# A change to a kernel

A Trainium2 kernel in raw Bass. Each change is traced through the code before it is run; then its result is given, and at the end why.

## The inputs

From the reference program:

~~~python
D_MODEL = 2048
BATCH = 1
SEQ = 256
DEPTH = 1
N_HEADS_MLA = 8
Q_LORA_RANK = 512
KV_LORA_RANK = 512
QK_NOPE_DIM = 128
QK_ROPE_DIM = 64
QK_HEAD_DIM = QK_NOPE_DIM + QK_ROPE_DIM
V_HEAD_DIM = 128
MLA_WIDTH = N_HEADS_MLA * V_HEAD_DIM
N_HEADS_SB = 8
SB_HEAD_DIM = 128
SB_WIDTH = N_HEADS_SB * SB_HEAD_DIM
D_FF = -(-8 * D_MODEL // (3 * 256)) * 256
D_IN = Q_LORA_RANK + KV_LORA_RANK + QK_ROPE_DIM + 3 * SB_WIDTH + 2 * D_MODEL
Q_BLOCK = 128
ROPE_THETA = 10000.0
EPS = 1e-6
D_MIX = D_MODEL
SSD_WIDTH = D_MIX // 2
ATT_WIDTH = D_MIX - SSD_WIDTH
SSD_HEAD_DIM = 64
SSD_HEADS = SSD_WIDTH // SSD_HEAD_DIM
SSD_GROUPS = 2
SSD_STATE = 128
SSD_CHUNK = 128
CONV_WIDTH = 4
CONV_CH = SSD_WIDTH + 2 * SSD_GROUPS * SSD_STATE
ATT_HEAD_DIM = 64
ATT_HEADS = ATT_WIDTH // ATT_HEAD_DIM
ATT_KV_HEADS = 4
ATT_GROUP = ATT_HEADS // ATT_KV_HEADS
KV_WIDTH = ATT_KV_HEADS * ATT_HEAD_DIM
CMP_BLOCK = 32
CMP_STRIDE = 16
CMP_HIDDEN = 256
SEL_BLOCK = 64
N_SELECT = 16
WINDOW = 512
def setup_inputs(seed=0):
    out = dict(first_inputs(seed))
    for name, value in second_inputs(seed + 1).items():
        if name != "x":
            out[name + "_2"] = value
    return out
def setup_inputs(seed=0):
    import zlib
    import numpy as np
    out = dict(_drawn_inputs(seed))
    spreads = {}
    factors = {'g_norm1': 5.475,
     'g_norm2': 3.36,
     'g_q_latent': 8.0,
     'g_kv_latent': 8.0,
     'g_q_head': 8.0,
     'g_k_head': 8.0,
     'conv_b_2': 48.924,
     'cmp_pe_k_2': 64.0,
     'cmp_pe_v_2': 22.94,
     'attn_norm_w_2': 8.0,
     'd_skip_2': 64.0,
     'ssd_norm_w_2': 27.791,
     'cmp_w1_k_2': 8.0,
     'cmp_w2_k_2': 8.0,
     'cmp_w1_v_2': 3.764,
     'cmp_w2_v_2': 2.865,
     'ffn_norm_w_2': 8.0}
    for name, (base, spread) in spreads.items():
        noise = np.random.default_rng([zlib.crc32(name.encode()), seed]).standard_normal(out[name].shape)
        drawn = base * np.exp(spread * noise) if base else spread * noise
        out[name] = jnp.asarray(drawn.astype(out[name].dtype))
    for name, factor in factors.items():
        out[name] = (out[name] * factor).astype(out[name].dtype)
    return out
~~~

## The kernel

This version passes the check below. Parts that the changes do not touch are left out, as marked.

~~~python
import numpy as np
import concourse.bass as bass
from concourse import mybir
F32 = mybir.dt.float32
F32R = mybir.dt.float32r
BF16 = mybir.dt.bfloat16
I32 = mybir.dt.int32
ALU = mybir.AluOpType
ACT = mybir.ActivationFunctionType
AX_X = mybir.AxisListType.X
P = 128
SEQ = 256
T = SEQ // P
D = 2048
KD = D // P
CW = 512
RAW, HI, LO = 4, 4, 2
ADA, ADA_K = 4, 2
# ... lines 19 to 23 left out
        self.sp = self.pe = self.act = self.dve = lambda eng, u, s: None
# ... lines 25 to 31 left out
class Gemm:
    def __init__(self, at, weights, k, n, lhs, cols=None, peeled=PEELED, k0=0):
        self.turn = None
        self.needs = None
        self.first_done = None
        self.beside = Beside()
        self.weights, self.n, self.lhs, self.k0 = weights, n, lhs, k0
        self.peeled = peeled
        self.S = k // 2
        self.col = cols or (lambda u: (CW * u, 2 * CW))
        self.w, self.c = at["w"], at["c"]
        at["w"] += n * self.S
        at["c"] += n
        self.hook_at = min(4, 3 * self.S // 4)
        assert self.S % 2 == 0 or n <= 2 * peeled
    def slots(self, u, j):
        for s in range(self.S):
            yield s, Count(self.w + u * self.S + s, 2 * self.S, j)
class Count:
    def __init__(self, first, per=0, j=None):
        self.first, self.per, self.j = first, per, j
    def __add__(self, n):
        return Count(self.first + n, self.per, self.j)
    def __sub__(self, n):
        return self + -n
    def __mod__(self, n):
        assert self.j is None or self.per % n == 0
        return self.first % n
    def times(self, n, of=1):
        assert self.j is None or self.per % of == 0
        return Count(self.first // of * n, self.per // of * n, self.j)
    @property
    def above_zero(self):
        assert self.j is None or self.first + self.per * PEELED > 0
        return self.j is not None or self.first > 0
    @property
    def value(self):
        return self.first if self.j is None else self.first + self.per * self.j
# ... lines 70 to 109 left out
def program(nc, A, out):
# ... lines 111 to 113 left out
    def place(name, at, shape, dt=F32):
# ... lines 115 to 121 left out
    XT = 57344
# ... lines 123 to 130 left out
    SM = 94208
    cols = place("cols", SM, [P])
# ... lines 133 to 161 left out
    ps = [nc.alloc_psum_tensor(f"ps{i}", [P, CW], F32) for i in range(8)]
# ... lines 163 to 175 left out
    raw_used, hi_ready, w_used = sem("raw_used"), sem("hi_ready"), sem("w_used")
    evac_done = sem("evac_done")
    ada_even, ada_block, ada_summed, ada_taken = (sem(f"ada_{n}") for n in ("even", "block", "summed", "taken"))
    turn_filled, turn_scaled = sem("turn_filled"), sem("turn_scaled")
    turn_hi, turn_lo = sem("turn_hi"), sem("turn_lo")
    start = sem("start_loaded")
    def wview(name):
        return A[name].rearrange("o (c p) n -> p (o c) n", p=P)
    at = dict(w=0, c=0)
    lhs_x = lambda part, k, t: (xt_lo if part else xt_hi)[:, k, t * P:(t + 1) * P]
    lhs_y = lambda part, k, t: (yt_lo if part else yt_hi)[:, k, t * P:(t + 1) * P]
    g_in = [Gemm(at, wview("w_in"), n, 16, lhs_x, peeled=8, k0=k0) for k0, n in ((0, 4), (4, 6), (10, 6))]
# ... lines 188 to 235 left out
    class Ada:
# ... lines 237 to 248 left out
        def load(self, sp, n=1):
            for v in range(self.loads, self.loads + n):
# ... lines 251 to 254 left out
                sp.dma_start(self.tile(v), wview("w_ada")[:, ADA_K * s:ADA_K * (s + 1), col:col + width]
                             ).then_inc(ada_first[v] if v < 2 * self.per else ada_loaded[v % ADA], 16)
            self.loads += n
        def multiply(self, dve, n=1):
            for v in range(self.slots, self.slots + n):
                b, s = divmod(v, self.per)
                width = self.blocks[b][1]
                rows = self.tile(v)
                if v < 2 * self.per:
                    dve.wait_ge(ada_first[v], 16)
                else:
                    dve.wait_ge(ada_loaded[v % ADA], 16 * ((v - 2 * self.per) // ADA) + 16)
                for k, part in enumerate((acc[:, b % 2, 0:width], acc_odd[:, 0:width])):
                    weight = ccol[:, ADA_K * s + k:ADA_K * s + k + 1]
                    if v >= 1:
                        dve.wait_ge((ada_even, ada_used)[k], v)
                    if s == 0:
                        if k == 0 and b > 1:
                            dve.wait_ge(ada_summed, b - 1)
                        if k == 1 and b > 0:
                            dve.wait_ge(ada_block, b)
                        ins = dve.tensor_scalar(part, rows[:, k, :], weight, None, ALU.mult)
                    else:
                        ins = dve.scalar_tensor_tensor(part, rows[:, k, :], weight, part, ALU.mult, ALU.add)
                    ins.then_inc((ada_even, ada_used)[k], 1)
                if s == self.per - 1:
                    dve.wait_ge(ada_used, v + 1)
                    part = acc[:, b % 2, 0:width]
                    dve.tensor_tensor(part, part, acc_odd[:, 0:width], ALU.add).then_inc(ada_block, 1)
            self.slots += n
# ... lines 285 to 306 left out
    ada = Ada()
    def sync_gemm(sp, g):
        def chunk(u, j, before):
            for s, w in g.slots(u, j):
                if j is None:
                    g.beside.sp(sp, u, s)
                if (w + (1 - RAW)).above_zero:
                    sp.wait_ge(raw_used, (w + (1 - RAW)).value)
                first, step = g.col(u)
                k = g.k0 + 2 * s
                src = halves(g, u)[:, k:k + 2, bass.ds(Count(first, step, j).value, CW)]
                sp.dma_start(raw[:, w % RAW, :, :], src).then_inc(loaded[w % RAW], 16)
        in_pairs(sp, g, chunk)
    def weights_high(act, w):
        act.wait_ge(loaded[w % RAW], (w.times(16, RAW) + 16).value)
        if (w + (1 - HI)).above_zero:
            act.wait_ge(w_used, (w + (1 - HI)).value)
        act.activation(w_hi[:, w % HI, :, :], raw[:, w % RAW, :, :], ACT.Copy).then_inc(hi_ready, 1)
    def weights_low(dve, w):
        dve.wait_ge(hi_ready, (w + 1).value)
        if (w + (1 - LO)).above_zero:
            dve.wait_ge(w_used, (w + (1 - LO)).value)
        dve.tensor_tensor(w_lo[:, w % LO, :, :], raw[:, w % RAW, :, :], w_hi[:, w % HI, :, :].bitcast(F32),
                          ALU.subtract).then_inc(raw_used, 1)
    def scalar_gemm(act, g, evac, carried=None, ahead=0):
        def hook(u, j):
            if evac:
                act.wait_ge(w_used, Count(g.w + (u + 1) * g.S, 2 * g.S, j).value)
                evac(Count(g.c + u, 2, j), u, j)
        def chunk(u, j, before):
            for s, w in g.slots(u, j):
                if s == g.hook_at and before and g.S != 2:
                    hook(u - 1, j)
                if g.turn and not before:
                    g.turn.high(act, s)
                if before or s >= ahead:
                    weights_high(act, w)
                if j is None:
                    if carried and not before and s == min(3, g.S - 1):
                        carried()
                    g.beside.act(act, u, s)
            if g.S == 2 and before:
                hook(u - 1, j)
        in_pairs(act, g, chunk)
        return lambda: hook(g.n - 1, None)
    def vector_gemm(dve, g, evac=None, carried=None, ahead=0):
        def hook(u, j):
            if evac:
                dve.wait_ge(w_used, Count(g.w + (u + 1) * g.S, 2 * g.S, j).value)
                evac(Count(g.c + u, 2, j), u, j)
        def chunk(u, j, before):
            for s, w in g.slots(u, j):
                if s == g.hook_at and before and g.S != 2:
                    hook(u - 1, j)
                if g.turn and not before:
                    if s == 0:
                        g.turn.scaled(dve, 0)
                    if s + 1 < g.S:
                        g.turn.scaled(dve, s + 1)
                    g.turn.low(dve, s)
                if before or s >= ahead:
                    weights_low(dve, w)
                if j is None:
                    if carried and not before and s == min(2, g.S - 1):
                        carried()
                    g.beside.dve(dve, u, s)
            if g.S == 2 and before:
                hook(u - 1, j)
        in_pairs(dve, g, chunk)
        return lambda: hook(g.n - 1, None)
    def tensor_gemm(pe, g, middle=None):
        def by_tokens(c, u, w):
            for t in range(T):
# ... lines 380 to 382 left out
                for s in (g.S - 2, g.S - 1):
# ... lines 384 to 395 left out
                    if t == 1:
                        mm.then_inc(w_used, 1)
# ... lines 398 to 400 left out
        def chunk(u, j, before):
# ... lines 402 to 405 left out
            for s, w in g.slots(u, j):
# ... lines 407 to 428 left out
                mm.then_inc(w_used, 1)
# ... lines 430 to 433 left out
    def keep_busy(pe, n, bank):
        for _ in range(n):
            pe.matmul(bank[:, :], ident16[:, :], ident16[:, None, :].broadcast_to([P, 4, P]), start=True, stop=True)
    turns = dict(n=0, split=0, low=0)
    class Turn:
# ... lines 439 to 445 left out
        def fill(self, pe, v):
            n = self.at + v
            if max(n - 2, self.at) > 0:
                pe.wait_ge(turn_scaled, max(n - 2, self.at))
            if self.after:
                self.after(pe, v)
            for k in range(2):
                for t in range(T):
                    mm = pe.transpose(ps_turn[n % 3][:, k * SEQ + t * P:k * SEQ + (t + 1) * P],
                                      self.src(2 * v + k, t), ident)
            mm.then_inc(turn_filled, 1)
        def ready(self, pe, v):
            if self.bias:
                pe.wait_ge(turn_lo, self.at_low + v + 1)
            else:
                pe.wait_ge(turn_scaled, self.at + v + 1)
        def scaled(self, dve, v):
# ... lines 463 to 472 left out
            last.then_inc(turn_scaled, 1)
        def low(self, dve, v):
# ... lines 475 to 483 left out
            elif self.scale is None:
                dve.tensor_tensor(self.lo[:, pair, :].rearrange("p a b -> p (a b)"), bank[:, :],
                                  self.hi[:, pair, :].rearrange("p a b -> p (a b)").bitcast(F32),
                                  ALU.subtract).then_inc(turn_scaled, 1)
            else:
# ... lines 489 to 492 left out
                last.then_inc(turn_scaled, 1)
        def high(self, act, v):
            n, pair = self.at + v, slice(2 * v, 2 * v + 2)
            bank = ps_turn[n % 3]
            if self.bias:
                act.wait_ge(turn_scaled, n + 1)
# ... lines 499 to 521 left out
    class Plain:
# ... lines 523 to 525 left out
        def tensor(self, pe):
            for v, (ins, _) in enumerate(self.units):
                n = self.at + v
                pe.wait_ge(turn_scaled, n - 2)
# ... lines 530 to 533 left out
        def vector(self, dve):
            for v, (_, copy) in enumerate(self.units):
                n = self.at + v
                dve.wait_ge(turn_filled, n + 1)
                copy(ps_turn[n % 3]).then_inc(turn_scaled, 1)
# ... lines 539 to 541 left out
    class Units:
# ... lines 543 to 545 left out
        def fill(self, pe, v):
            n = self.at + v
            pe.wait_ge(turn_scaled, n - 2)
            self.units[v][0](pe, ps_turn[n % 3]).then_inc(turn_filled, 1)
        def take(self, dve, v):
            n = self.at + v
            dve.wait_ge(turn_filled, n + 1)
            self.units[v][1](dve, ps_turn[n % 3]).then_inc(turn_scaled, 1)
# ... lines 554 to 612 left out
    BL = 3 * P
    H = 8
# ... lines 615 to 617 left out
    zs = place("zs", XT + 16384, [H, BL])
# ... lines 619 to 624 left out
    lat = [(place(f"lat{L}_hi", hi, [4, SEQ], F32R), place(f"lat{L}_lo", lo, [4, SEQ], F32R))
# ... lines 626 to 629 left out
    turn_lat = [latent_turn(0)]
# ... lines 631 to 637 left out
    turn_sb = Plain([sb_unit(d, c, u, s) for u in range(H // 2)
                     for d, c, s in ((qsb, Q0, sb_scale), (ksb, K0, 1.0))])
    z_filled, z_copied, z_abs, z_exp, z_log = (sem(f"z_{n}") for n in ("filled", "copied", "abs", "exp", "log"))
    z_even = sem("z_even")
    m_ready, neg_ready, arg_ready = sem("m_ready"), sem("neg_ready"), sem("arg_ready")
    tail_filled, a_ready = sem("tail_filled"), sem("a_ready")
    yb_filled, yb_hi, yb_lo = sem("yb_filled"), sem("yb_hi"), sem("yb_lo")
    gates_ready = sem("gates_ready")
    def keys_by_queries(pe, bank, lhs, rhs, start=True, stop=True):
        pe.matmul(bank[:, 0:SEQ], lhs(0), rhs(0, SEQ), start=start, stop=stop)
        return pe.matmul(bank[:, SEQ:BL], lhs(1), rhs(P, SEQ), start=start, stop=stop)
    def sb_tensor(pe):
        turn_sb.tensor(pe)
        pe.wait_ge(masks_ready, 1)
# ... lines 652 to 682 stand in the diff
                                 ALU.subtract).then_inc(neg_ready, 1)
# ... lines 684 to 712 stand in the diff
                act.wait_ge(z_copied, h + 1)
                act.activation(soft(h), zs[:, h, :], ACT.Abs).then_inc(z_even, 1)
                act.wait_ge(z_even, h // 2 + 1)
            else:
                act.wait_ge(z_abs, h // 2 + 1)
            act.activation(soft(h), soft(h), ACT.Exp, scale=-1.0).then_inc(z_exp, 1)
# ... lines 719 to 731 stand in the diff
        c0, c1 = ((GB0, NIN), (GA0, GB0))[i // 2]
        act.activation(proj[:, i % 2, c0:c1], proj[:, i % 2, c0:c1], ACT.Sigmoid).then_inc(gates_ready, 1)
    lat_sq = [place(f"lat_sq{i}", at_i, [CW]) for i, at_i in enumerate((197120, 199168, SCR + 4096, SCR + 6144))]
    rms_lat = Rms([proj[:, t, L * CW:(L + 1) * CW] for L in range(2) for t in range(T)], CW,
# ... lines 736 to 747 stand in the diff
    rope_k = proj[:, :, 512:1024].rearrange("p t (h d) -> p t h d", d=ROPE)
    rope_q_tmp = place("rope_q_tmp", SCR, [2, T, 8, 32])
    rope_k1 = place("rope_k1", SCR + 5120, [T, ROPE])
# ... lines 751 to 773 left out
    def small_vector(dve):
        dve.wait_ge(start_turned, 1)
        dve.tensor_copy(cols[:, :], ps_turn[0][:, 0:P]).then_inc(start_cols, 1)
# ... lines 777 to 796 left out
    def shift_columns(dve, vec, ks, gain):
        r = ROWS[gain][0]
        dve.wait_ge(ada_taken, ada.takes)
        dve.scalar_tensor_tensor(scol[:, 0, ks], acol[:, (vec + 1) * KD + ks.start:(vec + 1) * KD + ks.stop], 1.0,
                                 cols[:, r + ks.start:r + ks.stop], ALU.add, ALU.mult).then_inc(shifted, 1)
# ... lines 802 to 805 left out
    def gate_tensor(pe, i):
        pe.wait_ge(ada_taken, ada.sums)
# ... lines 808 to 830 left out
    def first_units(dve):
        for v in range(2):
# ... lines 833 to 835 left out
            last.then_inc(turn_scaled, 1)
        ada.take(dve, 1)
        shift_columns(dve, 0, slice(0, 4), "g1")
        dve.wait_ge(turn_scaled, 2)
# ... lines 840 to 854 left out
    def turn_x_scalar(act):
        act.wait_ge(shifted, 1)
        act.wait_ge(turn_scaled, 2)
# ... lines 858 to 875 left out
        g.beside.pe, g.beside.act, g.beside.dve = pe, act, dve
    g_in[0].needs = lambda pe, s: turn_x.ready(pe, s)
    g_in[1].needs = lambda pe, s: turn_x.ready(pe, 2 + s)
    g_in[2].needs = lambda pe, s: turn_x.ready(pe, 5 + s)
# ... lines 880 to 944 left out
    def evac_gate_b(c, u, j):
        col = Count(GB0 + CW * u, 2 * CW, j).value
        if u == 0 and j is None:
            nc.vector.wait_ge(gates_ready, 4)
            nc.vector.wait_ge(evac_done, g_ukv.c + g_ukv.n)
# ... lines 950 to 959 left out
    evac_uq = evac_scalar_to(lambda t, c: proj[:, t, bass.ds(Q0 + c, CW)])
# ... lines 961 to 963 left out
            act.activation(etmp[:, t * 64:(t + 1) * 64], proj[:, t, 1024:1088], ACT.Square,
                           accum_out=pesum[:, t:t + 1]).then_inc(sq_ready, 1)
    def head_square(act, i):
# ... lines 967 to 973 stand in the diff
        act.activation(sq_junk[:, i % 2, 0:w], src, ACT.Square,
                       accum_out=hstat[:, i // 16, 8 * t + h:8 * t + h + 1]).then_inc(sq_ready, 1)
    def heads_sums(dve):
        dve.wait_ge(sq_ready, T + 32)
        for t in range(T):
            dve.tensor_scalar(hs(1)[:, t, :], hs(1)[:, t, :], pesum[:, t:t + 1], None, ALU.add).then_inc(hn, 1)
# ... lines 980 to 996 left out
    def rope_key(dve):
# ... lines 998 to 1011 left out
        dve.tensor_tensor(x2, x2, t2, ALU.add).then_inc(roped_k, 1)
    def rope_queries(dve, step):
        wide = lambda a: a[:, :, None, :].broadcast_to([P, T, 8, 32])
# ... lines 1015 to 1021 stand in the diff
            dve.wait_ge(roped_q, 1)
            dve.tensor_tensor(t1, x2, wide(sin1), ALU.mult).then_inc(roped_q, 1)
            dve.tensor_tensor(t2, x1, wide(sin1), ALU.mult).then_inc(roped_q, 1)
        if step == 2:
# ... lines 1026 to 1028 left out
        if step == 3:
            dve.wait_ge(roped_q, 5)
            dve.tensor_tensor(x1, x1, t1, ALU.subtract).then_inc(roped_q, 1)
            dve.tensor_tensor(x2, x2, t2, ALU.add).then_inc(roped_q, 1)
    def qk_unit(dst, src, u, take):
        def fill(pe, bank):
            for k in range(2):
                for t in range(T):
                    mm = pe.transpose(bank[:, k * SEQ + t * P:k * SEQ + (t + 1) * P], src(t, 2 * u + k), ident)
            return mm
# ... lines 1039 to 1057 left out
    def mla_tensor(pe):
        pe.wait_ge(turn_scaled, turn_qk.at + 12)
        pe.wait_ge(ada_taken, ada.sums)
        pe.wait_ge(gate_rows, 1)
        pe.wait_ge(evac_done, g_psb.c + 3)
        for i in range(H + 4):
            if i < H:
                h = i
                if h == 2:
                    pe.wait_ge(evac_done, g_psb.c + 4)
# ... lines 1068 to 1133 left out
    def mla_scalar(act):
# ... lines 1135 to 1138 left out
        for i in range(H + 3):
# ... lines 1140 to 1148 left out
            if i >= 3:
                h = i - 3
                act.wait_ge(pt_filled, h + 1)
                act.activation(ptb[:, h % 2, :], pt_bank[h % 2][:, 0:BL], ACT.Copy).then_inc(pt_ready, 1)
# ... lines 1153 to 1158 left out
    g_pmla = Gemm(at, wview("w_proj_mla"), 8, 4, lhs_y, peeled=2)
    g_pmla.needs = lambda pe, s: pe.wait_ge(ya_lo, s + 1)
    merge_step = sem("merge_step")
    def evac_merge(c, u, j):
# ... lines 1163 to 1165 left out
        nc.vector.wait_ge(merge_step, Count(2 * u + 2, 4, j).value)
# ... lines 1167 to 1171 left out
    turn_m = Turn(lambda k, t: proj[:, t, GA0 + k * P:GA0 + (k + 1) * P], KD, xt_hi, xt_lo,
                  after=lambda pe, v: pe.wait_ge(evac_done, g_pmla.c + v // 2 + 1))
    g_out = Gemm(at, wview("w_out"), KD, 4, lhs_x, peeled=2)
    turned_beside(g_pmla, turn_m, {(2, 0): 0, (2, 1): 1, (3, 0): 2, (3, 1): 3})
    turned_beside(g_out, turn_m, {(0, 0): 4, (0, 1): 5, (0, 3): 6, (0, 4): 7})
    g_out.needs = turn_m.ready
# ... lines 1178 to 1180 left out
    def evac_residual(g, gate):
        first = res_n["n"]
        res_n["n"] += g.n * T if gate is not None else 0
        def evac(c, u, j):
            col = Count(CW * u, 2 * CW, j).value
            if gate is not None:
# ... lines 1187 to 1189 left out
                nc.vector.wait_ge(res_step, Count(first + 2 * u + 2, 4, j).value)
# ... lines 1191 to 1201 left out
    g_out.first_done, out_first = sem("out_first_tokens"), sem("out_first_added")
    def evac_out_last(dve):
        for t in range(T):
            if t == 0:
                dve.wait_ge(g_out.first_done, 1)
            else:
                dve.wait_ge(w_used, g_out.w + 4 * g_out.S)
# ... lines 1209 to 1212 left out
            dve.tensor_tensor(x[:, t, col], x[:, t, col], restmp[:, t, :], ALU.add).then_inc((out_first, evac_done)[t], 1)
# ... lines 1214 to 1224 left out
    def squares1(act, q):
        if q < 3:
            act.wait_ge(evac_done, g_out.c + q + 1)
        for t in range(T):
            if q == 3:
                act.wait_ge((out_first, evac_done)[t], (1, g_out.c + 4)[t])
# ... lines 1231 to 1241 left out
    def norm1_vector(dve):
        dve.wait_ge(sq1, 8)
        dve.tensor_reduce(total1, sums1, AX_X, ALU.add).then_inc(norm1, 1)
# ... lines 1245 to 1249 left out
    class Ffn:
        def __init__(self, name, w_gate, w_up, up0, w_down, scale, bias, gate, source=None, peeled=2):
            at_pair = lambda u: ((u % 2) * up0 + CW * (u // 2), CW)
            self.source = source
            after = lambda pe, v: pe.wait_ge(evac_done, (source or g_out).c + v // 2 + 1)
# ... lines 1255 to 1287 left out
            def down_needs(pe, s):
                pe.wait_ge(turn_scaled, self.at + min(s + 1, KF // 2))
# ... lines 1290 to 1312 left out
        def low(self, dve, pair):
            for v in range(2):
                n, m, k = self.unit(pair, v)
                dve.wait_ge(turn_hi, (m + 1).value)
                dve.tensor_tensor(ht_lo[:, bass.ds(k, 2), :].rearrange("p a b -> p (a b)"), ps_turn[v][:, :],
                                  ht_hi[:, bass.ds(k, 2), :].rearrange("p a b -> p (a b)").bitcast(F32),
                                  ALU.subtract).then_inc(turn_scaled, 1)
        def fill(self, pe, pair, c_end):
            pe.wait_ge(evac_done, c_end.value)
            for v in range(2):
                n, m, _ = self.unit(pair, v)
                pe.wait_ge(turn_scaled, (n - v).value)
                for k in range(2):
                    for t in range(T):
                        mm = pe.transpose(ps_turn[v][:, k * SEQ + t * P:k * SEQ + (t + 1) * P],
                                          hbuf[:, t, (2 * v + k) * P:(2 * v + k + 1) * P], ident)
                mm.then_inc(turn_filled, 1)
# ... lines 1330 to 1367 left out
        def tensor(self, pe):
            if not self.source:
                pe.wait_ge(evac_done, g_out.c + 3)
# ... lines 1371 to 1374 left out
            def middle(u, j):
                if u % 2 == 0 and (j is not None or u > 0):
                    self.fill(pe, Count(u // 2 - 1, 1, j), Count(self.g.c + u, 2, j))
# ... lines 1378 to 1381 left out
    w_f1 = wview("w_ffn_in")
    ffn1 = Ffn("ffn1", w_f1, w_f1, 5632, wview("w_ffn_out"),
               lambda k: scol[:, 0, k:k + 1], lambda k: acol[:, 3 * KD + k:3 * KD + k + 1], gt2, peeled=5)
    stations = [(g_in[0], u, s, (2 - s if u < 6 else 1 if u < 13 else 0)) for u in range(16) for s in range(2)]
# ... lines 1386 to 1393 stand in the diff
    stations += [(g_out, u, s, 1 if s < (7, 6, 6, 5)[u] else 0) for u in range(4) for s in range(8)]
    stations += [(ffn1.g, u, s, 1 if 1 <= u < 9 and s % 2 == 0 else 0) for u in range(10) for s in range(8)]
    ada_slots, ada_sums, ada_takes = {}, {}, {}
    total, done = 2 * ada.per, 2
    for i, (g, u, s, n) in enumerate(stations):
        total += n
        ada_slots[g, u, s] = n
        while total >= ada.per * (done + 1):
            later = [k[:3] for k in stations[i + 1:] if k[0] or k[2] == 0]
# ... lines 1403 to 1408 left out
    def ada_beside(g):
        sp0, pe0, dve0 = g.beside.sp, g.beside.pe, g.beside.dve
        def sp(eng, u, s):
# ... lines 1412 to 1425 left out
        g.beside.sp, g.beside.pe, g.beside.dve = sp, pe, dve
    def next_group(g, first_unit, ks, last):
# ... lines 1428 to 1441 left out
            if step(u, s) == 1:
                turn_x.scaled(eng, first_unit + 2)
        g.beside.pe, g.beside.act, g.beside.dve = pe, act, dve
# ... lines 1445 to 1474 stand in the diff
        if 2 <= 2 * u + s <= 5:
            rope_queries(eng, 2 * u + s - 2)
    g_ukv.beside.act, g_ukv.beside.dve = ukv_act, ukv_dve
# ... lines 1478 to 1502 left out
    def psb_dve(eng, u, s):
# ... lines 1504 to 1515 left out
        for v in FILLS.get(n - 1, ()):
            if v == 4:
                eng.wait_ge(turn_scaled, turn_qk.at + 4)
            if v >= 4:
                turn_qk.take(eng, v)
    g_psb.beside.pe, g_psb.beside.act, g_psb.beside.dve = psb_pe, psb_act, psb_dve
# ... lines 1522 to 1525 left out
        if (u, s) == (9, 5):
            gate_vector(eng, 1)
    def gate2_act(eng, u, s):
# ... lines 1529 to 1535 stand in the diff
        if (u, s) == (0, 0):
            turn_x_scalar(act)
        if (u, s) == (2, 0):
# ... lines 1539 to 1543 left out
    g_in[0].beside.act, g_in[0].beside.dve = front_act, front_dve
    out_pe, out_act = g_out.beside.pe, g_out.beside.act
# ... lines 1546 to 1553 left out
    g_out.beside.pe, g_out.beside.act = out_tensor, out_scalar
# ... lines 1555 to 1575 left out
    turn_a = Turn(lambda k, t: x[:, t, k * P:(k + 1) * P], KD, xt_hi, xt_lo, lambda k: rowcols("ga", k),
                  after=lambda pe, v: pe.wait_ge(evac_done, ffn1.down.c + v // 2 + 1))
# ... lines 1578 to 1590 left out
    ffn1.down.beside.pe, ffn1.down.beside.act, ffn1.down.beside.dve = down1_turns_pe, down1_turns_act, down1_turns_dve
# ... lines 1592 to 1594 left out
    g_b1.needs = turn_a.ready
# ... lines 1596 to 1604 left out
    g_b1.beside.act, g_b1.beside.dve = norm_a_act, norm_a_dve
# ... lines 1606 to 1609 left out
    def norm_a_scalar(act):
        act.wait_ge(evac_done, ffn1.down.c + 4)
# ... lines 1612 to 1648 left out
    def xbc_unit(u):
        def fill(pe, bank):
            for k in range(2):
                for t in range(T):
                    mm = pe.transpose(bank[:, k * SEQ + t * P:k * SEQ + (t + 1) * P],
                                      proj2[:, t, XBC + (2 * u + k) * P:XBC + (2 * u + k + 1) * P], ident)
            return mm
# ... lines 1656 to 1658 left out
    def xs_unit(t, m):
        def fill(pe, bank):
            for k in range(4):
                mm = pe.transpose(bank[:, k * P:(k + 1) * P], xc[:, 4 * m + k, t * P:(t + 1) * P], ident)
            return mm
        return fill, lambda dve, bank: dve.tensor_copy(xs[:, t, 512 * m:512 * (m + 1)], bank[:, :])
    def g_unit(g):
        def fill(pe, bank):
            return keys_by_queries(pe, bank, lambda kt: xc[:, 8 + g, kt * P:(kt + 1) * P],
                                   lambda a, z: xc[:, 10 + g, a:z])
        return fill, lambda dve, bank: dve.tensor_copy(gT[:, g, :], bank[:, 0:BL])
    def sums_fill(pe, bank):
        cum, after = const[:, C_CUM:C_CUM + P], const[:, C_AFTER:C_AFTER + P]
# ... lines 1672 to 1695 left out
    def seg_tensor(pe):
        for h in range(HS):
            yield seg_at(h)
            if h < 2:
                pe.wait_ge(turn_scaled, units.at + 13)
# ... lines 1701 to 1713 left out
            pe.matmul(b[:, 2 * P:BL], ident16[:, :], maskt, start=False, stop=True).then_inc(seg_filled, 1)
    def y_tensor(pe):
        for h in range(HS):
            yield seg_at(h) + 3
            if h == 0:
                pe.wait_ge(turn_scaled, units.at + 13)
# ... lines 1720 to 1735 left out
    def conv_vector(dve):
        for q in range(3):
            for n in range(16):
# ... lines 1739 to 1742 left out
                if j == 0:
                    dve.wait_ge(turn_scaled, units.at + c // 2 + 1)
                    dve.wait_ge(ssd_v, ssd_v_at["pad"])
                    dve.tensor_scalar(xc[:, c, :], src, w, None, ALU.mult).then_inc(conv, 1)
                else:
                    dve.wait_ge(conv, 16 * q + n - 3)
                    dve.scalar_tensor_tensor(xc[:, c, :], src, w, xc[:, c, :], ALU.mult, ALU.add).then_inc(conv, 1)
    def ssd_vector(dve):
# ... lines 1751 to 1753 left out
        dve.tensor_tensor(dtv[:, :, :], proj2[:, :, DT:DT + 16], bc(brd[:, 128:144]), ALU.add).then_inc(ssd_v, 1)
# ... lines 1755 to 1758 left out
        dve.scalar_tensor_tensor(dtv[:, :, :], dtv[:, :, :], 0.0, dtl[:, :, :], ALU.max, ALU.add).then_inc(ssd_v, 1)
# ... lines 1760 to 1766 left out
        for t in range(T):
            yield 46 + t
            dve.wait_ge(turn_scaled, units.at + 10)
# ... lines 1770 to 1775 left out
        for f in range(2):
# ... lines 1777 to 1779 left out
            for t in range(T):
                o = ys[:, t, 512 * f:512 * (f + 1)]
                dve.tensor_tensor(o, o, ps_y[t][:, :], ALU.add).then_inc(ssd_v, 1)
# ... lines 1783 to 1803 left out
    def decay_scalar(act):
# ... lines 1805 to 1809 left out
        for h in range(HS):
            yield seg_at(h) + 1
            act.wait_ge(seg_filled, h + 1)
            if h < 1:
                act.wait_ge(turn_scaled, units.at + 13)
# ... lines 1815 to 1831 left out
    def q_fill(src, u):
        def fill(pe, bank):
            for k in range(2):
                for t in range(T):
                    mm = pe.transpose(bank[:, k * SEQ + t * P:k * SEQ + (t + 1) * P],
                                      src[:, t, (2 * u + k) * P:(2 * u + k + 1) * P], ident)
            return mm
# ... lines 1839 to 1842 left out
    def flat_unit(n):
        i, pair = divmod(n, 2)
        c0 = (KC0, VC0)[i] + P * pair
        def fill(pe, bank):
            for k in range(2):
                for t in range(T):
                    mm = pe.transpose(bank[0:64, k * SEQ + t * P:k * SEQ + (t + 1) * P],
                                      proj2[:, t, c0 + 64 * k:c0 + 64 * (k + 1)], ident)
            return mm
# ... lines 1852 to 1901 left out
    g_oa.needs = turn_ys.ready
# ... lines 1903 to 1978 left out
    def k_unit(dst, c0):
        def fill(pe, bank):
            for k in range(2):
                for t in range(T):
                    mm = pe.transpose(bank[:, k * SEQ + t * P:k * SEQ + (t + 1) * P],
                                      proj2[:, t, c0 + k * P:c0 + (k + 1) * P], ident)
            return mm
# ... lines 1986 to 2019 left out
    def cs_unit(t):
        def fill(pe, bank):
            for n in range(8):
                a, i = n // 4, n % 4
                o = bank[:, 0:240].rearrange("p (a b i k) -> p a b i k", a=2, b=2, i=4)
                mm = pe.matmul(o[:, a, :, i, :], qu(4 * a + i)[:, t * P:(t + 1) * P], kcmp[:, a, :, :],
                               start=True, stop=True)
            return mm
# ... lines 2028 to 2032 left out
    def pcT_unit(t):
        def fill(pe, bank):
            for m in range(4):
                mm = pe.transpose(bank[:, m * P:(m + 1) * P],
                                  pc[:, t, 4 * m:4 * m + 4, :].rearrange("p n i -> p (n i)"), ident)
            return mm
# ... lines 2039 to 2120 left out
    def late_vector(dve):
        st = lambda i: cst[:, i, :].rearrange("p (t n) -> p t n", t=T)
        wide = lambda i: st(i)[:, :, :, None].broadcast_to([P, T, 16, 15])
        for v, name in enumerate(LATE):
# ... lines 2125 to 2135 left out
            if name == "qr3":
                yield 91
                dve.wait_ge(cmp_a, cmp_a_at["exp"])
                dve.tensor_reduce(st(1), cs[:, :, :, :], AX_X, ALU.add).then_inc(cmp_v, 1)
# ... lines 2140 to 2186 left out
    n_filled, n_max, n_exp, n_inv, n_ready = (sem(f"nsa_{n}") for n in ("filled", "max", "exp", "inverse", "ready"))
# ... lines 2188 to 2193 left out
    def nsa_tensor(pe):
        pe.wait_ge(turn_scaled, late_done["kw"])
        for i in range(UN + 5):
            if i == 1:
                pe.wait_ge(evac_done, g_oa.c + 3)
            if i == 3:
                pe.wait_ge(turn_scaled, late_done["pcT1"])
# ... lines 2201 to 2248 left out
    def nsa_vector(dve, evacuate):
# ... lines 2250 to 2252 left out
        dve.tensor_copy(mask3[:, SEQ:BL], maskq).then_inc(mask3_ready, 1)
        dve.wait_ge(mask3_ready, 3)
        for i in range(UN + 1):
# ... lines 2256 to 2259 left out
            if i < UN:
# ... lines 2261 to 2263 left out
                for t, (lo, up) in enumerate(SPAN):
                    dve.tensor_tensor_reduce(pb2[:, i % 4, lo:up], ps_s[i % 4][:, lo:up], mask3[:, lo:up], 1.0, -3.0e38,
                                             ALU.add, ALU.max, nst[:, 0, 2 * i + t:2 * i + t + 1]).then_inc(n_max, 1)
# ... lines 2267 to 2283 left out
    def nsa_scalar(act):
        for i in range(UN + 3):
# ... lines 2286 to 2293 left out
            if i >= 3:
# ... lines 2295 to 2298 left out
                act.activation(pt2[:, w % 4, :], ps_pt[w % 2][:, 0:BL], ACT.Copy).then_inc(npt_ready, 1)
# ... lines 2300 to 2302 left out
    g_ob.needs = lambda pe, s: pe.wait_ge(ya2_lo, 2 * s + 2)
# ... lines 2304 to 2315 left out
    g_ob.beside.act, g_ob.beside.dve = last_pair_act, last_pair_dve
# ... lines 2317 to 2344 left out
    ffn2.down.beside.act, ffn2.down.beside.dve = down2_squares, down2_gain
# ... lines 2346 to 2360 left out
    def final_norm(dve, t):
        dve.wait_ge(last_sq, 7 + t)
        dve.tensor_reduce(total[:, t:t + 1], sums[:, t, :], AX_X, ALU.add).then_inc(last_inv, 1)
# ... lines 2364 to 2371 left out
    def final_add(dve, t):
        bank = ps_gemm[2 * ((ffn2.down.c + 3) % 2) + t]
        dve.tensor_tensor(xq(t, 3), xq(t, 3), bank[:, :], ALU.add).then_inc(last_x, 1)
    def final_vector(dve):
# ... lines 2376 to 2378 left out
        dve.wait_ge(w_used, ffn2.down.w + 4 * ffn2.down.S)
# ... lines 2380 to 2384 left out
    def sp_end(sp):
        for t in range(T):
            for f, done in ((0, final0), (1, final)):
                sp.wait_ge(done, t + 1)
                sp.dma_start(out[0, t * P:(t + 1) * P, 1024 * f:1024 * (f + 1)], x[:, t, 1024 * f:1024 * (f + 1)]
                             ).then_inc(sem("out"), 16)
        sp.wait_ge(sem("out"), 64)
# ... lines 2392 to 2416 left out
    def w1_loads(q):
        q.wait_ge(turn_scaled, units.at + 12)
        for i, kv_ in enumerate("kv"):
            src = A[f"cmp_w1_{kv_}_2"].rearrange("o (u p) n -> p (o u) n", p=P)
            for f in range(4):
                q.wait_ge(w_used, g_b3.w + 14 + 12 * i + 3 * f)
                q.dma_start(w1[i][:, 4 * f:4 * f + 4, :], src[:, 4 * f:4 * f + 4, :]).then_inc(w1_loaded, 16)
    block = nc.Block()
    with block:
        @block.sync
        def _(sp):
            first_loads(sp)
# ... lines 2429 to 2435 stand in the diff
            sync_gemm(sp, g_out)
            sync_gemm(sp, ffn1.g)
            sync_gemm(sp, ffn1.down)
            sync_gemm(sp, g_b1)
            sync_gemm(sp, g_b3)
            sync_gemm(sp, g_oa)
            sync_gemm(sp, g_ob)
            sync_gemm(sp, ffn2.g)
            sync_gemm(sp, ffn2.down)
            sp_end(sp)
        @block.gpsimd
        def _(pool):
            ada.loads = 2 * ada.per
            pool.wait_ge(ada_used, 12)
            ada.load(pool, ada.per * (len(ada.blocks) - 2))
# ... lines 2451 to 2453 left out
        def _(act):
            start_scalar(act)
            last = scalar_gemm(act, g_in[0], evac_proj)
            scalar_gemm(act, g_in[1], None, last)
            scalar_gemm(act, g_in[2], None)
            rms_lat.scalar(act)
            turn_lat[0].scalar(act)
# ... lines 2461 to 2467 stand in the diff
            scalar_gemm(act, g_pmla, None, ahead=2)
            scalar_gemm(act, g_out, None, lambda: gate_load(act, 0, gt1))
            down = ffn1.scalar(act)
# ... lines 2471 to 2480 left out
        def _(dve):
# ... lines 2482 to 2487 left out
            ada.multiply(dve, 5)
            diag_vector(dve, rms_x.vector(dve))
            ada.multiply(dve, 1)
            row_vector(dve, 0, ps_gemm[3])
            first_units(dve)
            vector_gemm(dve, g_in[0], prepare_rest, ahead=1)
            last = vector_gemm(dve, g_in[1], evac_proj_more)
            vector_gemm(dve, g_in[2], evac_proj_more, last)()
            lat_vector(dve)
            ada.multiply(dve, 1)
# ... lines 2498 to 2504 stand in the diff
            merged = vector_gemm(dve, g_pmla, evac_merge, ahead=1)
            vector_gemm(dve, g_out, evac_out, merged)
            shift_columns(dve, 3, slice(0, KD), "g2")
            evac_out_last(dve)
            down = ffn1.vector(dve)
            vector_gemm(dve, g_b1, prepare_rest2, down)
            vector_gemm(dve, g_b3)
            nsa_vector(dve, vector_gemm(dve, g_oa, evac_oa))
            mixed = vector_gemm(dve, g_ob, evac_ob)
# ... lines 2514 to 2516 left out
        def _(pe):
            start_tensor(pe)
            small_tensor(pe)
            ada.sum(pe, 1)
            turn_x_tensor(pe)
            keep_busy(pe, 4, ps_gemm[2])
            ada.sum(pe, 1)
            keep_busy(pe, 10, ps_gemm[2])
            for g in g_in:
                tensor_gemm(pe, g)
            g_in2.tensor(pe, lambda: lat_tensor(pe))
            ada.sum(pe, len(ada_sums.get((None, 0, 0), ())))
# ... lines 2529 to 2536 stand in the diff
            tensor_gemm(pe, g_pmla)
            tensor_gemm(pe, g_out)
            ffn1.tensor(pe)
# ... lines 2540 to 2563 left out
~~~

## The check

Each version is built for the chip and then run in the instruction-level simulator with its race detector on. The run must end, and the outputs must be finite and agree with the reference within bounds. A version can fail by a data race, a semaphore race, a deadlock, NaN or inf, wrong values, a read of memory that it has not written, or a refusal by the build. The simulator fills memory that was never written with NaN and refuses most reads of bytes that still belong to an earlier tile.

## Change 1, to the kernel above

~~~diff
--- before.py
+++ after.py
@@ -652,31 +652,38 @@
         pe.wait_ge(ada_taken, ada.sums)
         for h in range(H):
             pe.wait_ge(turn_scaled, turn_sb.at + (2 * (h // 2) + 2 if h < 5 else 8))
-            b = ps[h]
+            b = score_bank(h)
             pe.matmul(b[:, 0:SEQ], ksb[:, h, 0:P], qsb[:, h, :], start=True, stop=False)
             pe.matmul(b[:, 0:P], ident16[:, :], maskz, start=False, stop=True)
             pe.matmul(b[:, SEQ:BL], ksb[:, h, P:SEQ], qsb[:, h, P:SEQ], start=True, stop=False)
             pe.matmul(b[:, SEQ:BL], ident16[:, :], maskz, start=False, stop=True).then_inc(z_filled, 1)
         pe.wait_ge(neg_ready, 2)
+        pe.wait_ge(z_copied, 2)
+        tensor_gemm(pe, g_uq0)
         pe.wait_ge(z_copied, H)
-        keep_busy(pe, 15, ps[H - 1])
         for h in range(H):
             pe.wait_ge(m_ready, h + 1)
-            b = ps[h]
+            if h >= 6:
+                pe.wait_ge(arg_ready, h - 3)
+            b = tail_bank(h)
             pe.matmul(b[:, 0:SEQ], neg_upto[:, :], soft(h)[:, 0:SEQ], start=True, stop=False)
             pe.matmul(b[:, P:SEQ], neg_ones[:, :], soft(h)[:, SEQ:BL], start=False, stop=True)
             pe.matmul(b[:, SEQ:BL], neg_upto[:, :], soft(h)[:, SEQ:BL], start=True, stop=True).then_inc(tail_filled, 1)
         for h in range(H):
             pe.wait_ge(a_ready, h + 1)
-            if h % 2 == 0:
-                pe.wait_ge(arg_ready, (h // 2 + 2 * (g_uq.c % 2)) % 4 + 1)
+            if h == 4:
+                pe.wait_ge(arg_ready, H)
             b = y_bank(h // 2)[:, (h % 2) * SEQ:(h % 2 + 1) * SEQ]
             v = lambda t: proj[:, t, V0 + h * P:V0 + (h + 1) * P]
             pe.matmul(b, v(0), zs[:, h, 0:SEQ], start=True, stop=False)
             mm = pe.matmul(b[:, P:SEQ], v(1), zs[:, h, SEQ:BL], start=False, stop=True)
             if h % 2:
                 mm.then_inc(yb_filled, 1)
-    y_bank = lambda u: ps[(u + 2 * (g_uq.c % 2)) % 4]
+    def bank_after(n):
+        return ps[(2 * (g_uq0.c % 2) + n) % 8]
+    score_bank = lambda h: bank_after(h)
+    tail_bank = lambda h: bank_after(2 + h if h < 6 else h - 2)
+    y_bank = lambda u: bank_after(2 + u)
     def sb_vector(dve):
         dve.memset(neg_ones[:, :], -1.0).then_inc(neg_ready, 1)
         dve.scalar_tensor_tensor(neg_upto[:, :], const[:, C_AFTER:C_AFTER + P], -1.0, ident, ALU.mult,
@@ -684,29 +691,31 @@
         turn_sb.vector(dve)
         for h in range(H):
             dve.wait_ge(z_filled, h + 1)
-            dve.tensor_copy(zs[:, h, :], ps[h][:, 0:BL]).then_inc(z_copied, 1)
+            dve.tensor_copy(zs[:, h, :], score_bank(h)[:, 0:BL]).then_inc(z_copied, 1)
             if h % 2:
                 dve.wait_ge(z_copied, h + 1)
                 dve.scalar_tensor_tensor(soft(h), zs[:, h, :], -1.0, zs[:, h, :], ALU.mult, ALU.max).then_inc(z_abs, 1)
-        ada.multiply(dve, 1)
-        weights_low(dve, Count(g_uq.w))
+        for s in range(2):
+            weights_low(dve, Count(g_uq0.w + s))
         for h in range(H):
             dve.wait_ge(z_log, h + 1)
             dve.wait_ge(z_copied, h + 1)
             dve.scalar_tensor_tensor(soft(h), zs[:, h, :], 0.0, soft(h), ALU.max, ALU.add).then_inc(m_ready, 1)
         for h in range(H):
             dve.wait_ge(tail_filled, h + 1)
-            dve.tensor_tensor(zs[:, h, :], zs[:, h, :], ps[h][:, 0:BL], ALU.add).then_inc(arg_ready, 1)
-        ada.multiply(dve, 2)
+            dve.tensor_tensor(zs[:, h, :], zs[:, h, :], tail_bank(h)[:, 0:BL], ALU.add).then_inc(arg_ready, 1)
+        weights_low(dve, Count(g_uq1.w))
+        ada.multiply(dve, 1)
         for u in range(H // 2):
             dve.wait_ge(yb_hi, u + 1)
             dve.tensor_tensor(yt_lo[:, 2 * u:2 * u + 2, :].rearrange("p a b -> p (a b)"), y_bank(u)[:, :],
                               yt_hi[:, 2 * u:2 * u + 2, :].rearrange("p a b -> p (a b)").bitcast(F32),
                               ALU.subtract).then_inc(yb_lo, 1)
+        ada.multiply(dve, 2)
     def sb_scalar(act):
         act.activation(epsc[:, 1:2], epsc[:, 0:1], ACT.Exp)
         for s in range(2):
-            weights_high(act, Count(g_uq.w + s))
+            weights_high(act, Count(g_uq0.w + s))
         act.wait_ge(turn_scaled, turn_sb.end)
         for h in range(H):
             if h % 2 == 0:
@@ -719,13 +728,18 @@
         for h in range(H):
             act.wait_ge(z_exp, h + 1)
             act.activation(soft(h), soft(h), ACT.Ln, bias=ones[:, 0:1]).then_inc(z_log, 1)
+        weights_high(act, Count(g_uq1.w))
         for h in range(H):
             act.wait_ge(arg_ready, h + 1)
             act.activation(zs[:, h, :], zs[:, h, :], ACT.Exp).then_inc(a_ready, 1)
+        weights_high(act, Count(g_uq1.w + 1))
         for u in range(H // 2):
             act.wait_ge(yb_filled, u + 1)
             act.activation(yt_hi[:, 2 * u:2 * u + 2, :].rearrange("p a b -> p (a b)"), y_bank(u)[:, :],
                            ACT.Copy).then_inc(yb_hi, 1)
+        act.wait_ge(w_used, g_uq0.w + 2)
+        act.wait_ge(tail_filled, H)
+        evac_uq(Count(g_uq0.c), 0, None)
     def gates_piece(act, i):
         if i == 0:
             act.wait_ge(evac_done, g_in2.c + 1)
@@ -736,12 +750,13 @@
                   lambda i: lat_sq[i][:, :], 8)
     turn_lat.append(latent_turn(1))
     lat_scaled = sem("lat_scaled")
-    g_uq = Gemm(at, wview("w_uq"), 4, 3, lambda part, k, t: lat[0][part][:, k, t * P:(t + 1) * P],
-                peeled=2)
+    lhs_lat = lambda part, k, t: lat[0][part][:, k, t * P:(t + 1) * P]
+    g_uq0 = Gemm(at, wview("w_uq"), 4, 1, lhs_lat, peeled=2)
+    g_uq1 = Gemm(at, wview("w_uq"), 4, 2, lhs_lat, cols=lambda u: (CW * (u + 1), 2 * CW), peeled=2)
     g_ukv = Gemm(at, wview("w_ukv"), 4, 4, lambda part, k, t: lat[1][part][:, k, t * P:(t + 1) * P],
                  peeled=2)
     g_psb = Gemm(at, wview("w_proj_sb"), 8, 4, lhs_y, peeled=2)
-    g_uq.needs, g_ukv.needs = turn_lat[0].ready, turn_lat[1].ready
+    g_uq0.needs, g_ukv.needs = turn_lat[0].ready, turn_lat[1].ready
     kv = place("kv", XT + 16384, [T, 2048])
     HQ, ROPE = 192, 64
     rope_q = proj[:, :, 0:512].rearrange("p t (h d) -> p t h d", d=ROPE)
@@ -967,7 +982,7 @@
         h, t = divmod(i % 16, T)
         src, w = (q4[:, t, h, :], HQ) if i < 16 else (k4[:, t, h, :], P)
         if i == 0:
-            act.wait_ge(evac_done, g_uq.c + g_uq.n)
+            act.wait_ge(evac_done, g_uq1.c + g_uq1.n)
         if i >= 16 and i % 4 == 0:
             act.wait_ge(evac_done, g_ukv.c + h // 2 + 1)
         act.wait_ge(sq_ready, T + i - 1)
@@ -1015,7 +1030,7 @@
         x1, x2 = rope_q[:, :, :, 0:32], rope_q[:, :, :, 32:64]
         t1, t2 = rope_q_tmp[:, 0], rope_q_tmp[:, 1]
         if step == 0:
-            dve.wait_ge(evac_done, g_uq.c + g_uq.n)
+            dve.wait_ge(evac_done, g_uq1.c + g_uq1.n)
             dve.tensor_tensor(rope_q[:, :, :, :], q4[:, :, :, P:HQ],
                               brd[:, 0:64][:, None, None, :].broadcast_to([P, T, 8, ROPE]), ALU.mult).then_inc(roped_q, 1)
         if step == 1:
@@ -1386,8 +1401,8 @@
     stations += [(g_in[1], u, s, (u < 4 or s < 2) * (u < 14)) for u in range(16) for s in range(3)]
     stations += [(g_in[2], u, s, 1 if s < 2 or u in (4, 10) else 0) for u in range(16) for s in range(3)]
     stations += [(None, 0, 0, 4)]
-    stations += [(g_uq, u, s, 1) for u in range(3) for s in range(2)]
-    stations += [(g_ukv, u, s, 1 if u in (0, 3) else 0) for u in range(4) for s in range(2)]
+    stations += [(g_uq1, u, s, 1) for u in range(2) for s in range(2)]
+    stations += [(g_ukv, u, s, 1 if u in (0, 1, 3) else 0) for u in range(4) for s in range(2)]
     stations += [(g_psb, u, s, 1 if 4 * u + s in (0, 1, 2, 3, 4, 5, 8) else 0) for u in range(4) for s in range(4)]
     stations += [(None, 0, 1, 7)]
     stations += [(g_pmla, u, s, 1 if s > (0, 0, 1, 1)[u] else 0) for u in range(4) for s in range(4)]
@@ -1445,30 +1460,31 @@
     next_group(g_in[0], 2, slice(4, 10), 28)
     next_group(g_in[1], 5, slice(10, 16), 43)
     def up_pe(eng, u, s):
-        if (u, s) == (0, 0):
+        if (u, s) == (0, 1):
             eng.wait_ge(lat_scaled, 4)
-        if u == 0:
-            turn_lat[1].fill(eng, s)
-        if (u, s) == (0, 1):
             eng.wait_ge(yb_lo, 4)
+            for v in range(2):
+                turn_lat[1].fill(eng, v)
     def up_act(eng, u, s):
         n = 2 * u + s
         if u == 1:
             turn_lat[1].high(eng, s)
         if n == 0:
             rope1_scalar(eng)
-        if 1 <= n <= 4:
+        if n in (1, 2):
             gates_piece(eng, n - 1)
-        if n == 5:
+        if n == 3:
             pe_squares(eng)
     def up_dve(eng, u, s):
         if u == 1:
             turn_lat[1].low(eng, s)
         if (u, s) == (1, 0):
             rope_key(eng)
-    g_uq.beside.pe, g_uq.beside.act, g_uq.beside.dve = up_pe, up_act, up_dve
+    g_uq1.beside.pe, g_uq1.beside.act, g_uq1.beside.dve = up_pe, up_act, up_dve
     def ukv_act(eng, u, s):
         n = 2 * u + s
+        if n < 2:
+            gates_piece(eng, n + 2)
         for i in ((), (), (0, 1, 2), (3, 4, 5), (6, 7, 8), (9, 10, 11), (12, 13), (14, 15))[n]:
             head_square(eng, i)
     def ukv_dve(eng, u, s):
@@ -1529,7 +1545,7 @@
         if (u, s) == (9, 7):
             gate_store(eng, 1)
     ffn1.g.beside.pe, ffn1.g.beside.dve, ffn1.g.beside.act = gate2_pe, gate2_dve, gate2_act
-    for g in g_in + [g_psb, g_uq, g_ukv, g_pmla, g_out, ffn1.g]:
+    for g in g_in + [g_psb, g_uq1, g_ukv, g_pmla, g_out, ffn1.g]:
         ada_beside(g)
     first_act, first_dve = g_in[0].beside.act, g_in[0].beside.dve
     def front_act(act, u, s):
@@ -2429,7 +2445,8 @@
             ada.load(sp, 2 * ada.per)
             for g in g_in:
                 sync_gemm(sp, g)
-            sync_gemm(sp, g_uq)
+            sync_gemm(sp, g_uq0)
+            sync_gemm(sp, g_uq1)
             sync_gemm(sp, g_ukv)
             sync_gemm(sp, g_psb)
             sync_gemm(sp, g_pmla)
@@ -2461,7 +2478,7 @@
             g_in2.copied(act)
             g_in2.scalar(act, lambda t: proj[:, t, 8192:NIN])
             sb_scalar(act)
-            up = scalar_gemm(act, g_uq, evac_uq, ahead=2)
+            up = scalar_gemm(act, g_uq1, lambda c, u, j: evac_uq(c, u + 1, j), ahead=2)
             up = scalar_gemm(act, g_ukv, evac_kv, up)
             scalar_gemm(act, g_psb, None, up)
             mla_scalar(act)
@@ -2498,7 +2515,7 @@
             first_latent_vector(dve)
             ada.take(dve, len(ada_takes.get((None, 0, 0), ())))
             sb_vector(dve)
-            vector_gemm(dve, g_uq, ahead=1)
+            vector_gemm(dve, g_uq1, ahead=1)
             vector_gemm(dve, g_ukv)
             vector_gemm(dve, g_psb, evac_gate_b)()
             mla_vector(dve)
@@ -2529,8 +2546,7 @@
             g_in2.turn(pe)
             pe.wait_ge(evac_done, g_in2.c + 1)
             sb_tensor(pe)
-            pe.wait_ge(yb_lo, 2)
-            tensor_gemm(pe, g_uq)
+            tensor_gemm(pe, g_uq1)
             tensor_gemm(pe, g_ukv)
             tensor_gemm(pe, g_psb)
             mla_tensor(pe)
~~~

### Trace

1. The hunks in order.
- `sb_tensor`: scores go to `score_bank(h)`. `tensor_gemm(pe, g_uq0)` now sits between scores and tails, `keep_busy` goes, tails use `tail_bank(h)`, and the waits on `arg_ready` change.
- Helpers: `bank_after(n) = ps[(2*(g_uq0.c % 2)+n) % 8]`, with score, tail and y banks built on it.
- `sb_vector`: two early `weights_low`, a third after the arguments, and `ada.multiply` moved.
- `sb_scalar`: `weights_high` for the slots of `g_uq1`, then the evacuation of `g_uq0`.
- Gemms: `g_uq` (n=3) becomes `g_uq0` (n=1) and `g_uq1` (n=2, columns shifted by CW).
- `head_square` and `rope_queries` wait on the end of `g_uq1`.
- `stations`: 6 slots on `g_uq` become 4 on `g_uq1`, and `g_ukv` gets 2 more.
- `up_*` and `ukv_act`: beside-work is repacked.
- Engine blocks: the calls are renamed, sync loads `g_uq0` and `g_uq1`, ACT evacuates `g_uq1` to column u + 1, and `pe.wait_ge(yb_lo, 2)` before the gemm goes.

2. Weight ring, with W = `g_uq0.w`. Slots W and W+1 belong to `g_uq0`, and W+2 to W+5 to `g_uq1`.
- High: W+2 needs `w_used` ≥ W-1 and W+3 needs ≥ W. Both hold once earlier gemms are done.
- Low: W+1 needs `w_used` ≥ W, and W+2 needs ≥ W+1, which the first slot of `g_uq0` gives.
- `ahead=2` on ACT and `ahead=1` on DVE match what was prepared (W+2 and W+3 high, W+2 low).
The ring closes.

3. Can PE, DVE and ACT block each other? PE issues 8 scores, then `g_uq0`, which needs low W and W+1. DVE makes them after its 8 copies, which need only `z_filled`. ACT made high W and W+1 before anything else. `m_ready` needs `z_log` from ACT, which waits for the turn copies, the score copies and `z_abs`. PE at tail 6 waits `arg_ready` ≥ 3, and tails 0 to 2 are already issued. DVE's low W+2 needs `w_used` ≥ W+1, already passed on PE. No cycle appears in the printed lines.

4. Tail and y banks, in offsets of `bank_after`. Scores take 0..7. `g_uq0` is meant for 0 and 1, after `z_copied` ≥ 2. Tails 0..5 take 2..7 after `z_copied` ≥ 8.
- Tail 6 takes offset 4 (tail 2 was there) after `arg_ready` ≥ 3, and tail 7 takes offset 5 (tail 3) after ≥ 4.
- y 0 takes offset 2 after `a_ready` ≥ 1, and ACT gave that only after `arg_ready` ≥ 1. y 1 takes offset 3 after `a_ready` ≥ 3.
- y 2 and y 3 take 4 and 5 after `arg_ready` ≥ 8.
All of these are ordered.

5. Evacuation of `g_uq0`: ACT waits `w_used` ≥ W+2 and `tail_filled` ≥ 8, then `evac_uq` for column 0. PE completes its matmuls in program order, so W+2 covers both token halves. The destination is `proj` from `Q0`, width 512. The place of `soft` is left out, and the wait on `tail_filled` covers its last readers. `g_uq1` writes its y-sharing banks only after `up_pe` or the gemm order allows. `tensor_gemm` bodies are partly left out, so that question continues in step 8.

6. Which value has `g_uq0.c % 2`? `g_in` has three Gemms of n = 16, so `at["c"]` is 48 after them. `g_in2` has a `.c`, and both `pe.wait_ge(evac_done, g_in2.c + 1)` and `gates_piece` wait for one evacuation of it. Its construction is left out. `evac_done` is one running count, and later waits such as `g_uq1.c + g_uq1.n` name columns in it, so a `g_in2` evacuation that did not take a number would leave those waits one short. Hence `g_in2.c` = 48 and `g_uq0.c` = 49, odd. The old expression `ps[(u + 2 * (g_uq.c % 2)) % 4]` fits that. The offset is then 2: scores 0..7 go to ps[2], ps[3], ps[4], ps[5], ps[6], ps[7], ps[0], ps[1].

7. Does the unchanged wait at the top of the score loop still protect the bank? The line is `pe.wait_ge(turn_scaled, turn_sb.at + (2 * (h // 2) + 2 if h < 5 else 8))`. The old banks were ps[h], so h = 0..3 used ps[0..3], the gemm banks (`y_bank` against the first columns of `g_uq` shows this), where no turn lies. The turn banks are `ps_turn[n % 3]`, three banks. With ps[0..3] for gemms they are among ps[4..7], so at least one of ps[4] and ps[5] is a turn bank.
- `Plain.tensor` for unit v waits `turn_scaled` ≥ at+v-2. After unit 7 PE knows only that at+5 has been reached, so units 0..4 are copied.
- Units 5, 6 and 7 occupy the three turn banks, one each. DVE reads them in `copy(ps_turn[n % 3]).then_inc(turn_scaled, 1)`.
- h=2 waits for at+4, already met, then writes ps[4]. h=3 waits for at+4 and writes ps[5]. Nothing on PE has seen the copy of whichever of units 5..7 is held there.
- h=4 waits at+6 and writes ps[6], while unit 6 or 7 may be there. h=5 waits at+8, too late.

Can another wait close it? Before the loop stand `masks_ready`, `ada_taken` and `evac_done` ≥ `g_in2.c + 1`, and none follows `turn_sb.vector`. The data waits on `qsb` and `ksb` are the same `turn_scaled` wait. So the score matmul of h=2 or h=3, with `start=True`, and the DVE copy of a turn bank are unordered. The Trainium skill on PSUM says the chip does not arbitrate a TensorE write against a VectorE read of one bank and quadrant, but raises `PSUM_COLLISION`. This is a data race.

8. Remaining places.
- With offset 2, `g_uq1` column 0 has c = 50 and uses ps[0] and ps[1], formerly tails 4 and 5. PE passed `arg_ready` ≥ 8 at h=4, so this closes.
- The y banks are ps[4..7]. `turn_lat[1].fill` moved behind `eng.wait_ge(yb_lo, 4)` in `up_pe`, and that closes its reuse.
- `stations`: 6 + 2 slots become 4 + 3, one fewer. DVE in `sb_vector` still does 1 + 2 = 3 multiplies. The old `g_ukv` count was 4 (u = 0, 3, two s each) and the new one is 6, so 6+4 = 4+6 and totals agree.
- `gates_piece` 0..3: n = 1, 2 in `g_uq1`, then 2 and 3 in `g_ukv`. All four are issued.

9. Ranking. The unordered PSUM access is met during the first scores, ahead of everything else. It depends on the odd column count, drawn from how `evac_done` is counted since the constructor of `g_in2` is left out. With an even count the score banks would stay ps[h], as before the change. The forecast is a data race on a turn bank, `score_bank(2)` or `score_bank(3)` against `turn_sb.vector`.

Verdict before the run: it fails with a data race (chance of passing: 17 in 100).

### Result

The version failed with a data race.

~~~text
PsumBankConflict: PSUM bank conflict (core 0): PE WRITE(ps5) and the earlier DVE READ(ps5) both use PSUM bank 5, partitions 0-31, and nothing orders them: the earlier instruction is DVE instruction #525 and engine PE is only synchronized with DVE instructions through #524.
Prior Instruction I-6456 : DVE TensorScalarPtr wait:S[turn_filled]>=16 out=[dt.float32@ksb_100_set+1024:[[2048, 128], [1, 512]]] in=[dt.float32@ps5_set:[[512, 128], [1, 512]], 1] op0=AluOpType.mult reverse0=False op1=AluOpType.bypass reverse1=False apply_transpose=False is_tensor_scalar_addr=False is_scalar_tensor_tensor=False is_tensor_tensor_scan=False negate_second_output=False  update:S[turn_scaled]++1
Current Instruction I-12183 :  PE Matmult wait:S[turn_scaled]>=14 out=[dt.float32@ps5_set:[[512, 128], [1, 256]]] in=[dt.float32@qsb_99_set+768:[[2048, 128], [1, 256]], dt.float32@ksb_100_set+768:[[2048, 128], [1, 128]]] start_tensor_calc=True stop_tensor_calc=False tile_size=(128, 128) tile_position=(0, 0) 
~~~

## Trying a fix

Step 7 found it. At h = 3 PE waits `turn_scaled` ≥ 14, hence `turn_sb.at` = 10, and writes ps5. DVE's #525 (`turn_filled` ≥ 16, n = 15) is unit 5's copy; PE knows #524. Bank ps6 at h = 4 likely has the same slip, so both need at+8.

~~~diff
--- before.py
+++ after.py
@@ -652,5 +652,5 @@
         pe.wait_ge(ada_taken, ada.sums)
         for h in range(H):
-            pe.wait_ge(turn_scaled, turn_sb.at + (2 * (h // 2) + 2 if h < 5 else 8))
+            pe.wait_ge(turn_scaled, turn_sb.at + (2 * (h // 2) + 2 if h < 3 else 8))
             b = score_bank(h)
             pe.matmul(b[:, 0:SEQ], ksb[:, h, 0:P], qsb[:, h, :], start=True, stop=False)
~~~

From h = 3 on, PE waits for 18, so all eight turn copies precede the writes to ps5, ps6 and ps7; h = 2 takes ps4, which is likely no turn bank. DVE finishes `turn_sb.vector` before it waits for any score, so no deadlock arises. The remaining risk is a second fault in left-out lines, such as a sum's use of ps4 against `y_bank(0)`, or the one-column gemm; the printed orders otherwise close. Chance of passing: 71 in 100.

The patched version passed the check.

The run bears out that the score writes to the turn banks are ordered after the copies that read those banks; scores 0 to 2 still wait for less than all eight copies. The patched version was not run on a chip. The patch cures the fault. "so both need at+8" is too strong: h = 3 needs at+6 for unit 5, h = 4 at+7 if unit 6 is there, a reading that rests on left-out lines. On that reading the patch also orders score 3 after the copies of units 6 and 7, and score 4 after that of unit 7, which the fault did not ask for.

## Why change 1 failed

Before the change, `ps[h]` first reached `ps5` at h = 5, where the unchanged line already waited for `turn_sb.at` + 8; the rotation moved that bank to an earlier trip, and the threshold stayed keyed to h.

The deciding rule is the Trainium skill's page "PSUM — Partial Sum Buffer": a TensorE write and a VectorE read of one bank and quadrant must be ordered; where the two meet, the chip raises `PSUM_COLLISION` and colliding reads mostly return wrong data. A chip is at risk when DVE has not finished unit 5's copy by the write of h = 3 (not run).

The trace in hindsight. Step 7 decided it: PE knows only `at`+5 while unit 5 still sits in a turn bank. A passage in step 8 is false: "6 + 2 slots become 4 + 3, one fewer". The `g_uq` and `g_ukv` stations were 6 + 4 and are now 4 + 6, ten both times, as that step's own last sum says.

Step 6 inferred the odd column count from the left-out `g_in2`; h = 3 on `ps5` confirms it. Step 7 left h = 2 or h = 3 open. It is h = 3. For all that PE knows, the three turn banks still hold pending units, and h = 2 on `ps[4]`, still waiting for 14, passes in the patched version, so `ps4` is no turn bank.

To carry over. When a change rotates which PSUM bank each trip of a loop uses, recompute every wait threshold keyed to the loop index against the last use of the new bank by another engine, including banks shared with a transpose ring.
